# Two-layer differential attention, gated linear attention and convolutional gated feed-forward network

A Trainium2 kernel in raw Bass, and a series of changes to it. Each change is traced through the code, then its result is given.

The residual tiles `x` stay in SBUF while every compute engine runs its own `Fori(0, L)` loop over two layers, each a stream of weight units for the mixer, the output projection and the feed-forward part. The sync queue loads each unit into one of two `raw` slots, the scalar engine copies it to `w_hi`, the GpSimd engine subtracts to get `w_lo`, and the tensor engine forms each weight product from three matmuls of high and low parts. Projections, head norm sums and gated linear attention share a ring of four PSUM banks; attention scores, transposes and attention outputs use `sc_ps`, `t_ps` and `o_ps`. The scalar engine evaluates Ln, Exp, Square and Silu, and the vector engine drains PSUM and applies norms, masks and state updates. Ordering between engines comes from semaphores, most of them counted with thresholds `layer * each + k`. A ring bank is taken after the count in `FREED` for the use four places earlier or, for the first four uses of a layer, after a count of `h_lo_ready`.

## The inputs

The reference program's inputs, by name, type and shape:

~~~text
x: float32 [1, 512, 1024]
norm1_g: float32 [2, 1024]
w_in: float32 [2, 1024, 3088]
gla_w_gk_up: float32 [2, 16, 256]
gla_b_gk: float32 [2, 256]
gla_norm_g: float32 [2, 128]
diff_q_norm_g: float32 [2, 64]
diff_k_norm_g: float32 [2, 64]
diff_lam_q1: float32 [2, 64]
diff_lam_k1: float32 [2, 64]
diff_lam_q2: float32 [2, 64]
diff_lam_k2: float32 [2, 64]
diff_sub_g: float32 [2, 128]
w_out: float32 [2, 1024, 1024]
norm2_g: float32 [2, 1024]
ffn_w_up: float32 [2, 1024, 5632]
ffn_conv_w: float32 [2, 3, 5632]
ffn_conv_b: float32 [2, 5632]
ffn_w_down: float32 [2, 2816, 1024]
~~~

## The kernel

This version passes the check below. Parts that the changes do not touch are left out, as marked.

~~~python
from contextlib import ExitStack
import concourse.bass as bass
import numpy as np
from concourse import mybir
F32 = mybir.dt.float32
F32R = mybir.dt.float32r
ALU = mybir.AluOpType
ACT = mybir.ActivationFunctionType
AX_X = mybir.AxisListType.X
P = 128
D = 1024
T = 512
L = 2
CHUNK = 64
EPS = 1e-6
KT = D // P
TT = T // P
NC = T // CHUNK
H = 4
DK = 64
DV = 128
DH = 64
RANK = 16
TAU = 16.0
FF = 2816
FT = FF // P
IN_SPLITS = (H * DK, H * DK, H * DV, H * DV, RANK, 2 * H * DH, 2 * H * DH, H * DV)
AHEAD = 3
RAW = 2
SLOTS = 4
DOWN_BLOCKS = (8, 8, 6)
NEG = -1.0e30
MIXER_UNITS = [("dv", 0), ("dv", 1), ("dv", 2), ("dv", 3), ("q", 0), ("k", 0), ("q", 1), ("k", 1),
               ("gk", 0), ("gk", 1), ("q", 2), ("k", 2), ("gv", 0), ("gv", 1), ("gv", 2), ("gv", 3),
               ("q", 3), ("k", 3), ("gq", 0), ("gq", 1), ("r", 0), ("r", 1), ("r", 2), ("r", 3)]
U_OUT = len(MIXER_UNITS)
U_UP = U_OUT + KT
U_DOWN = U_UP + 2 * FT
UNITS = U_DOWN + 3 * KT
assert UNITS % SLOTS == 0 and U_OUT % SLOTS == 0 and U_UP % SLOTS == 0 and U_DOWN % SLOTS == 0
UNIT_OF = {x: u for u, x in enumerate(MIXER_UNITS)}
PARTS = [[(0, 0), (1, 128)], [(2, 0)], [(3, 0)]]
STEPS = [(h, part) for h in range(H) for part in range(len(PARTS))]
SCORES_AT = [7, 8, 9, 10, 11, 12, 13, 14, 15, 19, 20, 21]
STEP_AT = {u: t for t, u in enumerate(SCORES_AT)}
SUMS = [("q0", 5), ("k0", 6), ("q1", 7), ("k1", 8), ("q2", 11), ("k2", 12), ("d0", 12), ("d1", 15),
        ("q3", 17), ("k3", 18), ("d2", 18), ("g0", 21), ("g1", 21), ("g2", 22), ("g3", 22), ("d3", 23)]
SUM_OF = {name: e for e, (name, _) in enumerate(SUMS)}
HEADS_LEAVE = [("d0", 11), ("d1", 14), ("d2", 17), ("g0", 20), ("g1", 20), ("g2", 21), ("g3", 21), ("d3", 23)]
OUT_ORDER = ["d0", "d1", "d2", "g0", "g1", "d3", "g2", "g3"]
OUT_TILE = {**{f"g{h}": h for h in range(H)}, **{f"d{h}": H + h for h in range(H)}}
# ... lines 52 to 76 left out
def ring_of_banks():
    uses = []
    for u, (kind, n) in enumerate(MIXER_UNITS):
        if kind in ("dv", "gk", "gv"):
            if n % 2 == 0:
                uses += [(kind, n), (kind, n + 1)]
        else:
            uses.append((kind, n))
        uses += [x for x in small_items(u) if x[0] in ("rtok", "low", "z", "sum", "suf", "dec", "kv", "go")]
    assert len(uses) % 4 == 0
    return uses
RING = ring_of_banks()
RING_AT = {x: n for n, x in enumerate(RING)}
C_N1 = 0
C_N2 = C_N1 + (L + 1) * KT
C_CONV = C_N2 + L * KT
C_GG = C_CONV + L * 4 * 2 * FT
C_SUB = C_GG + L
C_QG = C_SUB + L
C_KG = C_QG + L
C_LAMQ = C_KG + L
C_LAMK = C_LAMQ + 2 * L
N_PARAMS = C_LAMK + 2 * L
C_IDENT, C_BLOCKS, C_LATER, C_ONES = 0, P, 2 * P, 3 * P
C_HALVES = 4 * P
C_EPS = C_HALVES + 2
C_LAMINIT = C_EPS + 1
C_ONEMINUS = C_LAMINIT + L
N_CONSTS = C_ONEMINUS + L
def trunk(nc, x_in, units, low_in, gk_up_in, params_in, consts_in, out):
    with ExitStack() as ctx:
# ... lines 108 to 110 left out
        def place(name, shape, dt=F32, where=None):
            size = 4 * int(np.prod(shape[1:]))
            t = nc.alloc_sbuf_tensor_at(name, shape, dt, offset=at[0] if where is None else where)
            if where is None:
                at[0] += size + -size % 32
            return t
# ... lines 117 to 136 left out
        state = place("state", [P, NC, 2, DV], F32, b0 + 16384)
        probs = place("probs", [P, 2, T], F32, b0 + 24576)
        at_c = at[0]
        u_buf = place("u_buf", [P, SLOTS, T + 2])
        c_buf = place("c_buf", [P, SLOTS, T])
        a_buf = place("a_buf", [P, 2, T], F32, at_c)
        aT = place("aT", [P, 2, T], F32, at_c + 4096)
        sq = place("sq", [P, 2, T], F32, at_c + 8192)
        rs = place("rs", [P, 2, T], F32, at_c + 12288)
        rbc = place("rbc", [P, T])
        acc = place("acc", [P, T])
        sqx = place("sqx", [P, T])
        low_raw = place("low_raw", [P, L, KT * RANK])
        params = place("params", [P, N_PARAMS])
        consts = place("consts", [P, N_CONSTS])
        gk_up = place("gk_up", [RANK + 1, L, H * DK])
        rtok = place("rtok", [P, TT])
        neg_lam = place("neg_lam", [P, L])
        sub_g = place("sub_g", [P, L])
# ... lines 156 to 160 left out
        p_sum = place("p_sum", [P, 2, 4])
        p_rec = place("p_rec", [P, 2, 4])
        p_lam = place("p_lam", [P, 2, 2])
        decay = place("decay", [P, 2, NC])
        assert at[0] <= nc.sbuf_usable_end, (at[0], nc.sbuf_usable_end)
        low_hi = act_lo[:, 6, 0:KT * RANK]
        low_lo = act_lo[:, 7, 0:KT * RANK]
        gk_up_now = act_hi_f32[0:RANK + 1, 4, 0:H * DK]
        low_t = act_hi_f32[0:RANK + 1, 5, :]
        newton = act_lo_f32[:, 0:2, :]
        gate_tmp = act_hi_f32[:, 6:8, :]
        kd_tmp = act_hi_f32[:, 6:8, :]
        ident = consts[:, C_IDENT:C_IDENT + P]
        same_map = consts[:, C_BLOCKS:C_BLOCKS + P]
        later = consts[:, C_LATER:C_LATER + P]
        ones = consts[:, C_ONES:C_ONES + P]
        halves = consts[:, C_HALVES:C_HALVES + 2]
        eps = consts[:, C_EPS:C_EPS + 1]
        one = consts[:, C_ONES:C_ONES + 1]
        bank = [ctx.enter_context(nc.psum_tensor(f"bank{b}", [P, T], F32)) for b in range(4)]
        sc_ps = ctx.enter_context(nc.psum_tensor("sc_ps", [P, 2, T], F32))
        t_ps = ctx.enter_context(nc.psum_tensor("t_ps", [P, T], F32))
        o_ps = ctx.enter_context(nc.psum_tensor("o_ps", [P, T], F32))
        class Count:
            def __init__(self, name, each):
                self.sem, self.each = ctx.enter_context(nc.semaphore(name)), each
            def by(self, layer, k):
                return layer * self.each + k
        def sem(name):
            return ctx.enter_context(nc.semaphore(name))
        x_landed = [sem(f"x_landed{m}") for m in range(KT)]
        consts_landed = sem("consts_landed")
        raw_landed = [sem(f"raw_landed{s}") for s in range(RAW)]
        lam_prod_ready, lam_summed, lam_exp_ready = sem("lam_prod_ready"), sem("lam_summed"), sem("lam_exp_ready")
        lam_steps = sem("lam_steps")
        stored = sem("stored")
        hi_ready = Count("hi_ready", UNITS)
        lo_ready = Count("lo_ready", UNITS)
        unit_done = Count("unit_done", UNITS)
        x_ready = Count("x_ready", 2 * KT)
        h_hi_ready = Count("h_hi_ready", 2 * KT)
        h_lo_ready = Count("h_lo_ready", 2 * KT)
        sqx_ready = Count("sqx_ready", 2 * KT)
        acc_zeroed = Count("acc_zeroed", 2)
# ... lines 205 to 211 left out
        gv_ready = Count("gv_ready", 2 * TT)
        qk_raw = Count("qk_raw", 2 * H)
        qk_ready = Count("qk_ready", 2 * H)
        gq_ready = Count("gq_ready", 2)
        rg_ready = Count("rg_ready", H)
        squared = Count("squared", len(SUMS))
        summed = Count("summed", len(SUMS))
        ln_done = Count("ln_done", len(SUMS))
        rs_ready = Count("rs_ready", len(SUMS))
        rs_squared = Count("rs_squared", 2 * H)
        newton_product = Count("newton_product", 2 * H)
        newton_factor = Count("newton_factor", 2 * H)
        qk_scaled = Count("qk_scaled", 2 * H)
        o_copied = Count("o_copied", 2 * H)
        o_normed = Count("o_normed", 2 * H)
        gated = Count("gated", H)
        silu_done = Count("silu_done", H)
        o_hi_ready = Count("o_hi_ready", 2 * H)
        o_lo_ready = Count("o_lo_ready", 2 * H)
        n_steps = len(STEPS)
        scores_done = Count("scores_done", n_steps)
        masked = Count("masked", n_steps)
# ... lines 234 to 258 left out
        pads_zeroed = Count("pads_zeroed", 1)
        u_ready = Count("u_ready", 2 * FT)
        tap2_done = Count("tap2_done", 2 * FT)
        tap1_done = Count("tap1_done", 2 * FT)
        conv_done = Count("conv_done", 2 * FT)
        gate_ready = Count("gate_ready", FT)
        product_ready = Count("product_ready", FT)
        act_hi_ready = Count("act_hi_ready", FT)
        act_lo_ready = Count("act_lo_ready", FT)
        qk_sums = [e for e, (name, _) in enumerate(SUMS) if name[0] in "qk"]
        o_sums = [e for e, (name, _) in enumerate(SUMS) if name[0] in "dg"]
        FREED = {}
        for kind, n in RING:
            FREED[kind, n] = {
                "dv": lambda n: (v_ready, TT * (n // 2) + 2 * (n % 2) + 2), "gk": lambda n: (gk_ready, 2 * n + 2),
                "gv": lambda n: (gv_ready, TT * (n // 2) + 2 * (n % 2) + 2),
                "q": lambda n: (qk_raw, 2 * n + 1), "k": lambda n: (qk_raw, 2 * n + 2),
                "gq": lambda n: (gq_ready, n + 1), "r": lambda n: (rg_ready, n + 1),
                "rtok": lambda n: (ln_tokens, 2), "low": lambda n: (low_ready, 1),
                "z": lambda n: (la_ready, n + 1), "suf": lambda n: (kd_ready, n + 1),
                "dec": lambda n: (decay_ready, n + 1), "kv": lambda n: (state_ready, n + 1),
                "sum": lambda n: (newton_product, qk_sums.index(n) + 1) if n in qk_sums else (ln_done, n + 1),
                "go": lambda n: (squared, SUM_OF[f"g{n}"] + 1),
            }[kind](n)
        RS_USED = {**{e: (qk_ready, k + 1) for k, e in enumerate(qk_sums)},
                   **{e: (o_normed, k + 1) for k, e in enumerate(o_sums)}}
        def freed(n):
            return (h_lo_ready, 4 + n + 1) if n < 4 else FREED[RING[n - 4]]
        def take_bank(layer, use):
            n = RING_AT[use]
            last_use, k = freed(n)
            nc.tensor.wait_ge(last_use.sem, last_use.by(layer, k))
            return bank[n % 4]
        def take_two(layer, use):
            n = RING_AT[use]
            (a, k), (b, j) = freed(n), freed(n + 1)
            if a is not b:
                nc.tensor.wait_ge(a.sem, a.by(layer, k))
            nc.tensor.wait_ge(b.sem, b.by(layer, j))
        def bank_of(use):
            return bank[RING_AT[use] % 4]
        def head_slot(name):
            return OUT_TILE[name]
# ... lines 302 to 304 left out
            def load(n, s):
                sp.dma_start(raw[:, s, :], units[n]).then_inc(raw_landed[s], 16)
# ... lines 307 to 319 left out
        def _(pool):
            def split_lo(layer, u0, s):
                slot = s % SLOTS
                pool.wait_ge(hi_ready.sem, hi_ready.by(layer, u0 + s + 1))
                nc.gpsimd.tensor_tensor(w_lo[:, slot, :], raw[:, slot % RAW, :], w_hi[:, slot, :].bitcast(F32),
                                        ALU.subtract).then_inc(lo_ready.sem, 1)
            def add_square(layer, k, zeroed):
                pool.wait_ge(sqx_ready.sem, sqx_ready.by(layer, k + 1))
                pool.wait_ge(acc_zeroed.sem, acc_zeroed.by(layer, zeroed))
                pool.wait_ge(acc_added.sem, acc_added.by(layer, k))
                nc.gpsimd.tensor_tensor(acc[:, :], acc[:, :], sqx[:, :], ALU.add).then_inc(acc_added.sem, 1)
            for n in range(AHEAD):
                split_lo(0, 0, n)
# ... lines 333 to 351 left out
        def _(act):
            def activate(*args, **kw):
                return nc.scalar.activation(*args, **kw)
            def split_hi(layer, u0, s):
                slot = s % SLOTS
                act.wait_ge(raw_landed[slot % RAW],
                            layer * (UNITS // RAW * 16) + u0 * (16 // RAW) + (s // RAW + 1) * 16)
                if not (isinstance(layer, int) and layer * UNITS + u0 + s < SLOTS):
                    act.wait_ge(unit_done.sem, unit_done.by(layer, u0 + (s - SLOTS + 1)))
                activate(w_hi[:, slot, :], raw[:, slot % RAW, :], ACT.Copy).then_inc(hi_ready.sem, 1)
            def normed_tile(layer, k, m, g_col):
                act.wait_ge(acc_added.sem, acc_added.by(layer, k))
                activate(h_hi[:, m, :], x[:, m, :], ACT.Copy, scale=params[:, bass.ds(g_col, 1)]).then_inc(h_hi_ready.sem, 1)
                activate(sqx[:, :], x[:, m, :], ACT.Square).then_inc(sqx_ready.sem, 1)
            def rsqrt_mean(layer, which, dst, src, width):
                act.wait_ge(tokens_summed.sem, tokens_summed.by(layer, which + 1))
                activate(dst, src, ACT.Ln, scale=1.0 / width, bias=eps).then_inc(ln_tokens.sem, 1)
                act.wait_ge(ln_tokens.sem, ln_tokens.by(layer, which + 1))
                activate(dst, dst, ACT.Exp, scale=-0.5).then_inc(r_ready.sem, 1)
            def exp_and_ln():
                nc.scalar.preload_act_table_set("natural_log_exp_and_others")
            exp_and_ln()
            for dst, src in ((consts[:, :], consts_in), (params[:, :], params_in), (gk_up[:, :, :], gk_up_in),
                             (low_raw[:, :, :], low_in)):
                act.dma_start(dst, src).then_inc(consts_landed, 16)
            for m in range(KT):
                act.dma_start(x[:, m, :], x_in[m]).then_inc(x_landed[m], 16)
            for n in range(AHEAD):
                split_hi(0, 0, n)
            act.wait_ge(consts_landed, 64)
            for m in range(KT):
                act.wait_ge(x_landed[m], 16)
                normed_tile(0, m, m, C_N1 + m)
            act.wait_ge(lam_summed, 1)
            activate(lam_exp[:, :], t_ps[:, 0:2 * L], ACT.Exp).then_inc(lam_exp_ready, 1)
            def square_qk(layer, name):
                e = SUM_OF[name]
                j = 2 * int(name[1]) + (name[0] == "k")
                act.wait_ge(qk_raw.sem, qk_raw.by(layer, j + 1))
                if e >= 2:
                    act.wait_ge(summed.sem, summed.by(layer, e - 1))
                activate(sq[:, e % 2, :], qk[:, j, :], ACT.Square).then_inc(squared.sem, 1)
            def copy_and_square_head(layer, name):
                e, h = SUM_OF[name], int(name[1])
                if name[0] == "d":
                    act.wait_ge(pv_done.sem, pv_done.by(layer, len(PARTS) * (h + 1)))
                    src, dst, scale = o_ps, act_lo_f32[:, head_slot(name), :], 1.0
                else:
                    act.wait_ge(go_done.sem, go_done.by(layer, h + 1))
                    src, dst, scale = bank_of(("go", h)), act_hi_f32[:, head_slot(name), :], DK ** -0.5
                activate(dst, src[:, :], ACT.Copy, scale=scale).then_inc(o_copied.sem, 1)
                if e >= 2:
                    act.wait_ge(summed.sem, summed.by(layer, e - 1))
                activate(sq[:, e % 2, :], src[:, :], ACT.Square, scale=scale).then_inc(squared.sem, 1)
            def rsqrt_sum(layer, e):
                name = SUMS[e][0]
                width = DH if name[0] in "qk" else DV
                act.wait_ge(summed.sem, summed.by(layer, e + 1))
                if e >= 2:
                    last_use, k = RS_USED[e - 2]
                    act.wait_ge(last_use.sem, last_use.by(layer, k))
                activate(rs[:, e % 2, :], bank_of(("sum", e))[:, :], ACT.Ln, scale=1.0 / width, bias=eps)\
                    .then_inc(ln_done.sem, 1)
                act.wait_ge(ln_done.sem, ln_done.by(layer, e + 1))
                activate(rs[:, e % 2, :], rs[:, e % 2, :], ACT.Exp, scale=-0.5).then_inc(rs_ready.sem, 1)
                if e in qk_sums:
                    k = qk_sums.index(e)
                    act.wait_ge(rs_ready.sem, rs_ready.by(layer, e + 1))
                    if k >= 2:
                        act.wait_ge(qk_ready.sem, qk_ready.by(layer, k - 1))
                    activate(newton[:, k % 2, :], rs[:, e % 2, :], ACT.Square).then_inc(rs_squared.sem, 1)
            def exps(layer, t):
                h, part = STEPS[t]
                act.wait_ge(neg_max_ready.sem, neg_max_ready.by(layer, t + 1))
                if t >= 1:
                    act.wait_ge(a_ready.sem, a_ready.by(layer, t))
                for b, (i, c0) in enumerate(PARTS[part]):
                    n = (i + 1) * P
                    for j in range(2):
                        last = activate(probs[:, j, c0:c0 + n], sc_ps[:, j, c0:c0 + n], ACT.Exp,
                                        bias=neg_mx[:, t % 2, 2 * b + j:2 * b + j + 1], scale=DH ** -0.5,
                                        accum_out=p_sum[:, t % 2, 2 * b + j:2 * b + j + 1])
                last.then_inc(probs_ready.sem, 1)
            def copy_aT(layer, t):
                n = sum(i + 1 for i, _ in PARTS[STEPS[t][1]]) * P
                act.wait_ge(transposed.sem, transposed.by(layer, t + 1))
                if t >= 2:
                    act.wait_ge(pv_done.sem, pv_done.by(layer, t - 1))
                activate(aT[:, t % 2, 0:n], t_ps[:, 0:n], ACT.Copy).then_inc(aT_ready.sem, 1)
            def gate_logs(layer, p):
                tmp = gate_tmp[:, p, :]
                act.wait_ge(z_done.sem, z_done.by(layer, p + 1))
                activate(tmp, bank_of(("z", p))[:, :], ACT.Abs).then_inc(z_abs.sem, 1)
                act.wait_ge(z_abs.sem, z_abs.by(layer, p + 1))
                activate(tmp, tmp, ACT.Exp, scale=-1.0).then_inc(z_exp.sem, 1)
                act.wait_ge(z_exp.sem, z_exp.by(layer, p + 1))
                activate(tmp, tmp, ACT.Ln, bias=one).then_inc(z_log.sem, 1)
            def key_decays(layer, p):
                act.wait_ge(suffix_done.sem, suffix_done.by(layer, p + 1))
                act.wait_ge(la_ready.sem, la_ready.by(layer, p + 1))
                activate(kd_tmp[:, p, :], bank_of(("suf", p))[:, :], ACT.Exp, scale=1.0 / TAU).then_inc(kd_ready.sem, 1)
            def chunk_decays(layer, p):
                act.wait_ge(decay_done.sem, decay_done.by(layer, p + 1))
                activate(decay[:, p, :], bank_of(("dec", p))[:, 0:NC], ACT.Exp, scale=1.0 / TAU)\
                    .then_inc(decay_ready.sem, 1)
            def silu_r(layer, h):
                act.wait_ge(rg_ready.sem, rg_ready.by(layer, h + 1))
                r = act_lo_f32[:, head_slot(f"g{h}"), :]
                activate(r, r, ACT.Silu).then_inc(silu_done.sem, 1)
            def head_hi(layer, name, count, value):
                k = OUT_ORDER.index(name)
                act.wait_ge(count.sem, count.by(layer, value))
                slot = head_slot(name)
                activate(act_hi[:, slot, :], act_lo_f32[:, slot, :], ACT.Copy).then_inc(o_hi_ready.sem, 1)
            with act.Fori(0, L) as layer:
                for u, (kind, n) in enumerate(MIXER_UNITS):
                    split_hi(layer, 0, u + AHEAD)
                    if u - 1 in STEP_AT:
                        copy_aT(layer, STEP_AT[u - 1])
                    if u == 0:
                        rsqrt_mean(layer, 0, rbc[:, :], o_ps[:, :], D)
                        rsqrt_mean(layer, 1, rtok[:, :], bank_of(("rtok", 0))[:, 0:TT], D)
                    if kind in ("q", "k"):
                        square_qk(layer, f"{kind}{n}")
                    for name, at_unit in HEADS_LEAVE:
                        if at_unit == u:
                            copy_and_square_head(layer, name)
                    for e, (name, at_unit) in enumerate(SUMS):
                        if at_unit == u:
                            rsqrt_sum(layer, e)
                    if u in STEP_AT:
# ... lines 483 to 515 left out
                def conv_col(tap, i, s):
                    return layer * (4 * 2 * FT) + i * 2 + (C_CONV + tap * 2 * FT + s // 2 + (s % 2) * FT)
                def up_stage(i, s, first):
# ... lines 519 to 526 left out
                    if s % 2 == 1:
                        act.wait_ge(conv_done.sem, conv_done.by(layer, n))
                        activate(c_buf[:, s - 1, :], c_buf[:, s - 1, :], ACT.Silu).then_inc(gate_ready.sem, 1)
                    elif s > 0 or not first:
                        hi_of_product(i * 2 + (s // 2 - 1), (s - 1) % SLOTS)
                def hi_of_product(j, s):
                    act.wait_ge(product_ready.sem, product_ready.by(layer, j + 1))
                    activate(act_hi[:, j, :], c_buf[:, s, :], ACT.Copy).then_inc(act_hi_ready.sem, 1)
                exp_and_ln()
                rsqrt_mean(layer, 2, rbc[:, :], o_ps[:, :], D)
# ... lines 537 to 554 left out
        def _(dve):
            def tt(out_, a, b, op):
                return nc.vector.tensor_tensor(out_, a, b, op)
            def stt(out_, a, scalar, b, op0, op1):
                return nc.vector.scalar_tensor_tensor(out=out_, in0=a, scalar=scalar, in1=b, op0=op0, op1=op1)
            def normed_lo(layer, k, m, g_col):
                dve.wait_ge(h_hi_ready.sem, h_hi_ready.by(layer, k + 1))
                stt(h_lo[:, m, :], x[:, m, :], params[:, bass.ds(g_col, 1)], h_hi[:, m, :].bitcast(F32),
                    ALU.mult, ALU.subtract).then_inc(h_lo_ready.sem, 1)
# ... lines 564 to 574 left out
            stt(neg_lam[:, :], lam_diff[:, :], -1.0, consts[:, C_LAMINIT:C_LAMINIT + L], ALU.mult, ALU.subtract)\
                .then_inc(lam_steps, 1)
            dve.wait_ge(lam_steps, 3)
            def prepare_layer(layer):
                low = low_raw[:, layer, :]
                nc.vector.tensor_copy(low_hi, low).then_inc(layer_ready.sem, 1)
                nc.vector.tensor_copy(gk_up_now, gk_up[:, layer, :]).then_inc(layer_ready.sem, 1)
                nc.vector.memset(low_t, 1.0).then_inc(layer_ready.sem, 1)
                dve.wait_ge(layer_ready.sem, layer_ready.by(layer, 3))
                tt(low_lo, low, low_hi.bitcast(F32), ALU.subtract).then_inc(layer_ready.sem, 1)
            def leave_psum(layer, u):
                kind, n = MIXER_UNITS[u]
                dve.wait_ge(unit_done.sem, unit_done.by(layer, u + 1))
                if kind in ("dv", "gv", "gk"):
                    if n % 2 == 1:
                        g = n // 2
                        dve.wait_ge(r_ready.sem, r_ready.by(layer, 2))
                        for t in range(TT):
                            src = bank_of((kind, 2 * g + t // 2))[:, t % 2 * 256:t % 2 * 256 + 256]
                            dst, count = {"dv": (vd[:, t, g * 256:g * 256 + 256], v_ready),
                                          "gv": (vg[:, t, g * 256:g * 256 + 256], gv_ready),
                                          "gk": (kg[:, t // 2, t % 2 * 256:t % 2 * 256 + 256], gk_ready)}[kind]
                            nc.vector.tensor_scalar(dst, src, rtok[:, t:t + 1], None, ALU.mult).then_inc(count.sem, 1)
                    return
                dst, count = {"q": (qk[:, 2 * n, :], qk_raw), "k": (qk[:, 2 * n + 1, :], qk_raw),
                              "gq": (gq[:, n % 2, :], gq_ready),
                              "r": (act_lo_f32[:, head_slot(f"g{n}"), :], rg_ready)}[kind]
                dve.wait_ge(r_ready.sem, r_ready.by(layer, 1))
                tt(dst, bank_of((kind, n))[:, :], rbc[:, :], ALU.mult).then_inc(count.sem, 1)
            def maxima(layer, t):
                h, part = STEPS[t]
# ... lines 606 to 620 left out
            def combine(layer, t):
                h, part = STEPS[t]
                blocks = PARTS[part]
                n = len(blocks)
                dve.wait_ge(probs_ready.sem, probs_ready.by(layer, t + 1))
                nc.vector.reciprocal(p_rec[:, t % 2, 0:2 * n], p_sum[:, t % 2, 0:2 * n]).then_inc(rec_ready.sem, 1)
                dve.wait_ge(rec_ready.sem, rec_ready.by(layer, t + 1))
                odd = p_rec[:, t % 2, 0:2 * n].rearrange("p (b j) -> p b j", j=2)[:, :, 1]
# ... lines 629 to 644 left out
            def apply_norm(layer, e):
                name = SUMS[e][0]
                h = int(name[1])
                if name[0] in "qk":
                    t, g, count = (qk[:, 2 * h + (name[0] == "k"), :],
                                   params[:, bass.ds(layer + (C_QG if name[0] == "q" else C_KG), 1)], qk_ready)
                elif name[0] == "d":
                    t, g, count = act_lo_f32[:, head_slot(name), :], sub_g[:, bass.ds(layer, 1)], o_normed
                else:
                    t, g, count = act_hi_f32[:, head_slot(name), :], params[:, bass.ds(layer + C_GG, 1)], o_normed
                dve.wait_ge(rs_ready.sem, rs_ready.by(layer, e + 1))
                if name[0] in "dg":
                    stt(t, t, g, rs[:, e % 2, :], ALU.mult, ALU.mult).then_inc(count.sem, 1)
                    return
                k = qk_sums.index(e) + 1
                stt(t, t, g, rs[:, e % 2, :], ALU.mult, ALU.mult).then_inc(qk_scaled.sem, 1)
                dve.wait_ge(rs_squared.sem, rs_squared.by(layer, k))
                step = newton[:, (k - 1) % 2, :]
                stt(step, bank_of(("sum", e))[:, :], DH * EPS, step, ALU.add, ALU.mult)\
                    .then_inc(newton_product.sem, 1)
                dve.wait_ge(newton_product.sem, newton_product.by(layer, k))
                nc.vector.tensor_scalar(step, step, -0.5 / DH, 1.5, ALU.mult, ALU.add)\
                    .then_inc(newton_factor.sem, 1)
                dve.wait_ge(qk_scaled.sem, qk_scaled.by(layer, k))
                dve.wait_ge(newton_factor.sem, newton_factor.by(layer, k))
                tt(t, t, step, ALU.mult).then_inc(count.sem, 1)
            def log_gates(layer, p):
                dve.wait_ge(z_log.sem, z_log.by(layer, p + 1))
                stt(la[:, p, :], bank_of(("z", p))[:, :], 0.0, gate_tmp[:, p, :], ALU.min, ALU.subtract)\
                    .then_inc(la_ready.sem, 1)
            def decay_keys(layer, p):
                dve.wait_ge(kd_ready.sem, kd_ready.by(layer, p + 1))
                dve.wait_ge(gk_ready.sem, gk_ready.by(layer, TT))
                tt(kg[:, p, :], kg[:, p, :], kd_tmp[:, p, :], ALU.mult).then_inc(k_decayed.sem, 1)
            def next_state(layer, c):
                dve.wait_ge(kv_done.sem, kv_done.by(layer, c + 1))
# ... lines 681 to 694 left out
            def gate_head(layer, h):
                slot = head_slot(f"g{h}")
                dve.wait_ge(silu_done.sem, silu_done.by(layer, h + 1))
                dve.wait_ge(o_normed.sem, o_normed.by(layer, RS_USED[SUM_OF[f"g{h}"]][1]))
                tt(act_lo_f32[:, slot, :], act_lo_f32[:, slot, :], act_hi_f32[:, slot, :], ALU.mult)\
                    .then_inc(gated.sem, 1)
            def head_lo(layer, name):
                slot = head_slot(name)
                dve.wait_ge(o_hi_ready.sem, o_hi_ready.by(layer, OUT_ORDER.index(name) + 1))
                tt(act_lo[:, slot, :], act_lo_f32[:, slot, :], act_hi[:, slot, :].bitcast(F32), ALU.subtract)\
                    .then_inc(o_lo_ready.sem, 1)
            with dve.Fori(0, L) as layer:
# ... lines 707 to 743 left out
                dve.wait_ge(tokens_summed.sem, tokens_summed.by(layer, 2))
                nc.vector.memset(acc[:, :], 0.0).then_inc(acc_zeroed.sem, 1)
                with dve.Fori(0, KT // SLOTS) as i:
                    for s in range(SLOTS):
                        m = i * SLOTS + s
                        dve.wait_ge(unit_done.sem, unit_done.by(layer, i * SLOTS + (U_OUT + s + 1)))
                        tt(x[:, m, :], x[:, m, :], bank[s][:, :], ALU.add).then_inc(x_ready.sem, 1)
                        dve.wait_ge(x_ready.sem, x_ready.by(layer, m + 1))
                        normed_lo(layer, m + KT, m, layer * KT + i * SLOTS + (C_N2 + s))
# ... lines 753 to 755 left out
                def conv_col(tap, i, s):
                    return layer * (4 * 2 * FT) + i * 2 + (C_CONV + tap * 2 * FT + s // 2 + (s % 2) * FT)
                def convolve(i, s):
                    n = i * SLOTS + s
                    dve.wait_ge(tap2_done.sem, tap2_done.by(layer, n + 1))
                    stt(c_buf[:, s, :], u_buf[:, s, 1:T + 1], params[:, bass.ds(conv_col(1, i, s), 1)], c_buf[:, s, :],
                        ALU.mult, ALU.add).then_inc(tap1_done.sem, 1)
                    dve.wait_ge(tap1_done.sem, tap1_done.by(layer, n + 1))
                    stt(c_buf[:, s, :], u_buf[:, s, 0:T], params[:, bass.ds(conv_col(0, i, s), 1)], c_buf[:, s, :],
                        ALU.mult, ALU.add).then_inc(conv_done.sem, 1)
                def product(j, n, s):
                    dve.wait_ge(gate_ready.sem, gate_ready.by(layer, j + 1))
                    dve.wait_ge(conv_done.sem, conv_done.by(layer, n + 1))
                    tt(c_buf[:, s, :], c_buf[:, s, :], c_buf[:, s - 1, :], ALU.mult).then_inc(product_ready.sem, 1)
                def lo_of_product(j, s):
                    dve.wait_ge(act_hi_ready.sem, act_hi_ready.by(layer, j + 1))
                    tt(act_lo[:, j, :], c_buf[:, s, :], act_hi[:, j, :].bitcast(F32), ALU.subtract)\
                        .then_inc(act_lo_ready.sem, 1)
# ... lines 774 to 797 left out
                dve.wait_ge(tokens_summed.sem, tokens_summed.by(layer, 3))
                nc.vector.memset(acc[:, :], 0.0).then_inc(acc_zeroed.sem, 1)
                with dve.Fori(0, KT // SLOTS) as i:
                    for s in range(SLOTS):
                        m = i * SLOTS + s
                        dve.wait_ge(unit_done.sem, unit_done.by(layer, i * (3 * SLOTS) + (U_DOWN + 3 * (s + 1))))
                        tt(x[:, m, :], x[:, m, :], bank[s][:, :], ALU.add).then_inc(x_ready.sem, 1)
                        dve.wait_ge(x_ready.sem, x_ready.by(layer, m + KT + 1))
                        normed_lo(layer, m + 2 * KT, m, layer * KT + i * SLOTS + (C_N1 + KT + s))
        @block.tensor
        def _(pe):
            def mm(out_, lhsT, rhs, start, stop, **kw):
                return nc.tensor.matmul(out_, lhsT, rhs, start=start, stop=stop, **kw)
            def three(out_, hi, lo, rhs_hi, rhs_lo, start, stop, **kw):
                mm(out_, hi, rhs_hi, start, False, **kw)
                mm(out_, lo, rhs_hi, False, False, **kw)
                return mm(out_, hi, rhs_lo, False, stop, **kw)
            def weights(s, k):
                return w_hi[:, s, k * P:(k + 1) * P], w_lo[:, s, k * P:(k + 1) * P]
            def middle(layer, u):
                if u - 2 in STEP_AT:
                    values(layer, STEP_AT[u - 2])
            def rows_tile(layer, u):
                kind, n = MIXER_UNITS[u]
                s = u % SLOTS
                pe.wait_ge(lo_ready.sem, lo_ready.by(layer, u + 1))
                b = take_bank(layer, (kind, n))
                for k in range(KT):
                    if k == KT // 2:
                        middle(layer, u)
                    last = three(b[:, :], *weights(s, k), h_hi[:, k, :], h_lo[:, k, :], k == 0, k == KT - 1)
                last.then_inc(unit_done.sem, 1)
# ... lines 830 to 851 left out
            def sum_tokens(layer, added):
                pe.wait_ge(acc_added.sem, acc_added.by(layer, added))
                mm(o_ps[:, :], ones, acc[:, :], True, True).then_inc(tokens_summed.sem, 1)
            def scores(layer, t):
                h, part = STEPS[t]
                pe.wait_ge(qk_ready.sem, qk_ready.by(layer, 2 * h + 2))
                pe.wait_ge(probs_ready.sem, probs_ready.by(layer, t))
                for i, c0 in PARTS[part]:
                    for j in range(2):
                        rows = slice(j * DH, (j + 1) * DH)
                        last = mm(sc_ps[:, j, c0:c0 + (i + 1) * P], qk[rows, 2 * h, i * P:(i + 1) * P],
                                  qk[rows, 2 * h + 1, 0:(i + 1) * P], True, True)
                last.then_inc(scores_done.sem, 1)
            def transposes(layer, t):
                pe.wait_ge(a_ready.sem, a_ready.by(layer, t + 1))
                pe.wait_ge(aT_ready.sem, aT_ready.by(layer, t))
                n = 0
                for i, c0 in PARTS[STEPS[t][1]]:
                    for j in range(i + 1):
                        last = nc.tensor.transpose(t_ps[:, n * P:(n + 1) * P],
                                                   a_buf[:, t % 2, c0 + j * P:c0 + (j + 1) * P], ident)
                        n += 1
                last.then_inc(transposed.sem, 1)
            def values(layer, t):
                h, part = STEPS[t]
                pe.wait_ge(aT_ready.sem, aT_ready.by(layer, t + 1))
                pe.wait_ge(v_ready.sem, v_ready.by(layer, 2 * TT))
                if part == 0:
                    if h == 0:
# ... lines 881 to 886 left out
                        last = mm(o_ps[:, i * P:(i + 1) * P], vd[:, j, h * DV:(h + 1) * DV],
                                  aT[:, t % 2, n * P:(n + 1) * P], j == 0, j == i)
                        n += 1
                last.then_inc(pv_done.sem, 1)
            def small(layer, kind, n):
                if kind == "ss":
                    pe.wait_ge(ln_tokens.sem, ln_tokens.by(layer, 0))
                    sum_tokens(layer, KT)
                elif kind == "rtok":
                    b = take_bank(layer, ("rtok", 0))
                    for t in range(TT):
                        last = mm(b[:, t:t + 1], acc[:, t * P:(t + 1) * P], ones[:, 0:1], True, True)
                    last.then_inc(tokens_summed.sem, 1)
                elif kind == "T":
                    transposes(layer, n)
                elif kind == "scores":
                    scores(layer, n)
                elif kind == "sum":
                    b = take_bank(layer, ("sum", n))
                    pe.wait_ge(squared.sem, squared.by(layer, n + 1))
                    m = same_map if SUMS[n][0][0] in "qk" else ones
                    mm(b[:, :], m, sq[:, n % 2, :], True, True).then_inc(summed.sem, 1)
                elif kind == "low":
                    b = take_bank(layer, ("low", 0))
# ... lines 911 to 923 left out
                elif kind == "suf":
                    b = take_bank(layer, ("suf", n))
                    pe.wait_ge(la_ready.sem, la_ready.by(layer, n + 1))
                    mm(b[:, :], later, la[:, n, :], True, True).then_inc(suffix_done.sem, 1)
                elif kind == "dec":
                    b = take_bank(layer, ("dec", n))
# ... lines 930 to 934 left out
                elif kind == "kv":
                    b = take_bank(layer, ("kv", n))
                    pe.wait_ge(k_decayed.sem, k_decayed.by(layer, 2))
                    pe.wait_ge(gv_ready.sem, gv_ready.by(layer, 2 * TT))
                    t, rows = n // 2, slice(n % 2 * CHUNK, (n % 2 + 1) * CHUNK)
                    for a in range(2):
# ... lines 941 to 944 left out
                elif kind == "go":
# ... lines 946 to 952 left out
                    last.then_inc(go_done.sem, 1)
            pe.wait_ge(consts_landed, 64)
            pe.wait_ge(lam_prod_ready, 1)
            mm(t_ps[:, 0:2 * L], ones, lam_prod[:, :], True, True).then_inc(lam_summed, 1)
            pe.wait_ge(lam_exp_ready, 1)
            with pe.Fori(0, L) as layer:
                for u in range(U_OUT):
# ... lines 960 to 978 left out
                def up_unit(i, s, first):
                    pe.wait_ge(lo_ready.sem, lo_ready.by(layer, i * SLOTS + (U_UP + s + 1)))
                    free = 2 * KT - SLOTS + s + 1
                    if first and s > 0:
                        pe.wait_ge(h_lo_ready.sem, h_lo_ready.by(layer, free))
                    if not first:
                        pe.wait_ge(u_ready.sem, u_ready.by(layer, i * SLOTS + (s - SLOTS + 1)))
                    for k in range(KT):
                        if first and s == 0:
                            pe.wait_ge(h_lo_ready.sem, h_lo_ready.by(layer, max(KT + k + 1, free)))
                        last = three(bank[s][:, :], *weights(s, k), h_hi[:, k, :], h_lo[:, k, :], k == 0, k == KT - 1)
                    last.then_inc(unit_done.sem, 1)
# ... lines 991 to 1016 left out
    def columns(w, c0):
        return w[:, c0:c0 + P].reshape(-1, P, P).transpose(1, 0, 2).reshape(P, -1)
# ... lines 1019 to 1040 left out
def columns_of_params(inputs):
    def tiles(a):
        return a.reshape(-1, P).T
    cols = [tiles(inputs["norm1_g"]), np.zeros((P, KT), np.float32), tiles(inputs["norm2_g"])]
    for layer in range(L):
        cols += [tiles(inputs["ffn_conv_w"][layer]), tiles(inputs["ffn_conv_b"][layer])]
    cols += [tiles(inputs["gla_norm_g"]), tiles(inputs["diff_sub_g"])]
    cols += [np.tile(inputs[k].T, (2, 1)) for k in ("diff_q_norm_g", "diff_k_norm_g")]
    cols += [np.pad(inputs[k].T, ((0, P - DH), (0, 0))) for k in ("diff_lam_q1", "diff_lam_q2", "diff_lam_k1", "diff_lam_k2")]
    return np.concatenate(cols, axis=1)
def constants():
    row, col = np.arange(P)[:, None], np.arange(P)[None, :]
    same = row // CHUNK == col // CHUNK
    init = [0.8 - 0.6 * float(np.exp(-0.3 * layer)) for layer in range(L)]
    cols = [row == col, same, same & (row > col), np.ones((P, P)), row // CHUNK == np.arange(2)[None, :],
            np.full((P, 1), EPS), np.tile([init], (P, 1)), np.tile([[1.0 - v for v in init]], (P, 1))]
    return np.concatenate([np.asarray(c, np.float32) for c in cols], axis=1)
def kernel(**inputs):
# ... lines 1059 to 1069 left out
    args = [nc.dram_tensor(k, v.shape, mybir.dt.from_np(v.dtype), kind="ExternalInput").ap() for k, v in arrays.items()]
    args.append(nc.dram_tensor("out_x", (KT, P, T), F32, kind="ExternalOutput").ap())
# ... lines 1072 to 1075 left out
~~~

## The check

Each version is built for the chip and then run in the instruction-level simulator with its race detector on. The run must end, and the outputs must be finite and agree with the reference within bounds. A version can fail by a data race (a PSUM bank conflict among them), a semaphore race, a deadlock, NaN or inf, wrong values, a read of memory that it has not written, or a refusal by the build. The simulator fills memory that was never written with NaN and refuses most reads of bytes that still belong to an earlier tile.

## Change 1, to the kernel above

~~~diff
--- before.py
+++ after.py
@@ -167,7 +167,6 @@
         low_lo = act_lo[:, 7, 0:KT * RANK]
         gk_up_now = act_hi_f32[0:RANK + 1, 4, 0:H * DK]
         low_t = act_hi_f32[0:RANK + 1, 5, :]
-        newton = act_lo_f32[:, 0:2, :]
         gate_tmp = act_hi_f32[:, 6:8, :]
         kd_tmp = act_hi_f32[:, 6:8, :]
         ident = consts[:, C_IDENT:C_IDENT + P]
@@ -218,10 +217,6 @@
         summed = Count("summed", len(SUMS))
         ln_done = Count("ln_done", len(SUMS))
         rs_ready = Count("rs_ready", len(SUMS))
-        rs_squared = Count("rs_squared", 2 * H)
-        newton_product = Count("newton_product", 2 * H)
-        newton_factor = Count("newton_factor", 2 * H)
-        qk_scaled = Count("qk_scaled", 2 * H)
         o_copied = Count("o_copied", 2 * H)
         o_normed = Count("o_normed", 2 * H)
         gated = Count("gated", H)
@@ -265,8 +260,6 @@
         product_ready = Count("product_ready", FT)
         act_hi_ready = Count("act_hi_ready", FT)
         act_lo_ready = Count("act_lo_ready", FT)
-        qk_sums = [e for e, (name, _) in enumerate(SUMS) if name[0] in "qk"]
-        o_sums = [e for e, (name, _) in enumerate(SUMS) if name[0] in "dg"]
         FREED = {}
         for kind, n in RING:
             FREED[kind, n] = {
@@ -277,9 +270,11 @@
                 "rtok": lambda n: (ln_tokens, 2), "low": lambda n: (low_ready, 1),
                 "z": lambda n: (la_ready, n + 1), "suf": lambda n: (kd_ready, n + 1),
                 "dec": lambda n: (decay_ready, n + 1), "kv": lambda n: (state_ready, n + 1),
-                "sum": lambda n: (newton_product, qk_sums.index(n) + 1) if n in qk_sums else (ln_done, n + 1),
+                "sum": lambda n: (ln_done, n + 1),
                 "go": lambda n: (squared, SUM_OF[f"g{n}"] + 1),
             }[kind](n)
+        qk_sums = [e for e, (name, _) in enumerate(SUMS) if name[0] in "qk"]
+        o_sums = [e for e, (name, _) in enumerate(SUMS) if name[0] in "dg"]
         RS_USED = {**{e: (qk_ready, k + 1) for k, e in enumerate(qk_sums)},
                    **{e: (o_normed, k + 1) for k, e in enumerate(o_sums)}}
         def freed(n):
@@ -414,12 +409,6 @@
                     .then_inc(ln_done.sem, 1)
                 act.wait_ge(ln_done.sem, ln_done.by(layer, e + 1))
                 activate(rs[:, e % 2, :], rs[:, e % 2, :], ACT.Exp, scale=-0.5).then_inc(rs_ready.sem, 1)
-                if e in qk_sums:
-                    k = qk_sums.index(e)
-                    act.wait_ge(rs_ready.sem, rs_ready.by(layer, e + 1))
-                    if k >= 2:
-                        act.wait_ge(qk_ready.sem, qk_ready.by(layer, k - 1))
-                    activate(newton[:, k % 2, :], rs[:, e % 2, :], ACT.Square).then_inc(rs_squared.sem, 1)
             def exps(layer, t):
                 h, part = STEPS[t]
                 act.wait_ge(neg_max_ready.sem, neg_max_ready.by(layer, t + 1))
@@ -653,21 +642,7 @@
                 else:
                     t, g, count = act_hi_f32[:, head_slot(name), :], params[:, bass.ds(layer + C_GG, 1)], o_normed
                 dve.wait_ge(rs_ready.sem, rs_ready.by(layer, e + 1))
-                if name[0] in "dg":
-                    stt(t, t, g, rs[:, e % 2, :], ALU.mult, ALU.mult).then_inc(count.sem, 1)
-                    return
-                k = qk_sums.index(e) + 1
-                stt(t, t, g, rs[:, e % 2, :], ALU.mult, ALU.mult).then_inc(qk_scaled.sem, 1)
-                dve.wait_ge(rs_squared.sem, rs_squared.by(layer, k))
-                step = newton[:, (k - 1) % 2, :]
-                stt(step, bank_of(("sum", e))[:, :], DH * EPS, step, ALU.add, ALU.mult)\
-                    .then_inc(newton_product.sem, 1)
-                dve.wait_ge(newton_product.sem, newton_product.by(layer, k))
-                nc.vector.tensor_scalar(step, step, -0.5 / DH, 1.5, ALU.mult, ALU.add)\
-                    .then_inc(newton_factor.sem, 1)
-                dve.wait_ge(qk_scaled.sem, qk_scaled.by(layer, k))
-                dve.wait_ge(newton_factor.sem, newton_factor.by(layer, k))
-                tt(t, t, step, ALU.mult).then_inc(count.sem, 1)
+                stt(t, t, g, rs[:, e % 2, :], ALU.mult, ALU.mult).then_inc(count.sem, 1)
             def log_gates(layer, p):
                 dve.wait_ge(z_log.sem, z_log.by(layer, p + 1))
                 stt(la[:, p, :], bank_of(("z", p))[:, :], 0.0, gate_tmp[:, p, :], ALU.min, ALU.subtract)\
~~~

The change removes the Newton refinement of the q and k norms, with its buffer and semaphores, so one `stt` scales each tile and increments `qk_ready`, and a `sum` bank is freed by `ln_done`. Two things are to be checked: whether the Ln activation in `rsqrt_sum` is the last reader of each `sum` bank, and whether `rs` from Ln and Exp alone keeps the outputs within bounds.

In `rsqrt_sum` the Ln activation reads `bank_of(("sum", e))`, writes `rs[:, e % 2, :]` and increments `ln_done`; the Exp then works on `rs` in place. The second reader was the `stt` with `DH * EPS`, which the diff deletes. The remaining `stt(t, t, g, rs[:, e % 2, :], ALU.mult, ALU.mult)` has no bank operand. `rsqrt_sum` runs in ascending `e`, so `ln_done` at n + 1 marks the last read of sum n, and the next user of the bank waits for that count.

That `stt` waits for `rs_ready` and raises `qk_ready` once for each of eight tiles. `RS_USED` holds the Ln of e + 2 until then, and `scores` asks for 2h + 2.

On values, `rs` is exp(-0.5 ln(S/64 + EPS)), already the reciprocal root. The deleted factor 1.5 - 0.5(S/64 + EPS)rs² equals 1 apart from the error of `rs`. The Trainium skill's page "ScalarE: Activation LUTs" measures Exp within 165 ULP on [1, 2) and computes 187 over [-10, 10], about 2e-5. `rbc`, `rtok` and the d and g norms use unrefined Ln and Exp already, so q and k now have the precision of those terms.

Verdict: it passes the check.

Result: the version passed the check.

## Change 2, to the kernel above

~~~diff
--- before.py
+++ after.py
@@ -865,6 +865,8 @@
             def transposes(layer, t):
                 pe.wait_ge(a_ready.sem, a_ready.by(layer, t + 1))
                 pe.wait_ge(aT_ready.sem, aT_ready.by(layer, t))
+                if t == 0:
+                    pe.wait_ge(lam_exp_ready, 1)
                 n = 0
                 for i, c0 in PARTS[STEPS[t][1]]:
                     for j in range(i + 1):
@@ -893,9 +895,9 @@
                     pe.wait_ge(ln_tokens.sem, ln_tokens.by(layer, 0))
                     sum_tokens(layer, KT)
                 elif kind == "rtok":
-                    b = take_bank(layer, ("rtok", 0))
+                    pe.wait_ge(probs_ready.sem, probs_ready.by(layer, 0))
                     for t in range(TT):
-                        last = mm(b[:, t:t + 1], acc[:, t * P:(t + 1) * P], ones[:, 0:1], True, True)
+                        last = mm(sc_ps[:, 0, t:t + 1], acc[:, t * P:(t + 1) * P], ones[:, 0:1], True, True)
                     last.then_inc(tokens_summed.sem, 1)
                 elif kind == "T":
                     transposes(layer, n)
~~~

The change sends the `rtok` matmuls to `sc_ps` instead of a ring bank, behind a `probs_ready` wait, and makes the first transposes wait for `lam_exp_ready`. Two things are to be checked: whether the second `rsqrt_mean` reads the PSUM columns that the `rtok` matmuls write, and whether `scores` writes `sc_ps` only after the `rtok` values there have been read.

`rsqrt_mean(layer, 1, rtok[:, :], bank_of(("rtok", 0))[:, 0:TT], D)` is untouched and reads a ring bank. The `rtok` matmuls now write four columns of `sc_ps[:, 0, :]` and raise `tokens_summed` to 2, which lets that read go. Ring places 0 and 1 are dv 0 and dv 1. From place 4 on, a use stands behind `v_ready`, which `leave_psum` gives only after `r_ready` 2, the result of this very `rsqrt_mean`. So `rtok` holds place 2 or 3, the first use of `bank[2]` or `bank[3]`.

The next user of that bank, four places on, waits for the `FREED` entry `(ln_tokens, 2)`, which the Ln itself raises. The prologue matmul writes `t_ps`. In layer 0 the Ln therefore reads a bank that nobody has written.

`scores` waits for `qk_ready` 2, which needs `rsqrt_sum` at units 5 and 6. The scalar queue is strict FIFO, so those follow the `u == 0` read. The order holds, but it protects `sc_ps` columns that no `rsqrt_mean` reads. The run stops at the ring bank.

Verdict: it reads memory that it has not written, or goes out of bounds.

Result: the version read memory that it had not written, or went out of bounds.

~~~text
RuntimeError: Attempt to read data for psum tensor bank2 (id: 3) accessed memory that's uninitialized
~~~

## Change 3, to the kernel above

~~~diff
--- before.py
+++ after.py
@@ -382,6 +382,13 @@
             for m in range(KT):
                 act.wait_ge(x_landed[m], 16)
                 normed_tile(0, m, m, C_N1 + m)
+                if m in (0, 3):
+                    split_hi(0, 0, m // 3)
+                if m == 1:
+                    for dst, src in ((consts[:, :], consts_in), (low_raw[:, :, :], low_in), (gk_up[:, :, :], gk_up_in)):
+                        act.dma_start(dst, src).then_inc(consts_landed, 16)
+            split_hi(0, 0, 2)
+            act.wait_ge(consts_landed, 48)
             act.wait_ge(lam_summed, 1)
             activate(lam_exp[:, :], t_ps[:, 0:2 * L], ACT.Exp).then_inc(lam_exp_ready, 1)
             def square_qk(layer, name):
@@ -470,7 +477,7 @@
                         copy_aT(layer, STEP_AT[u - 1])
                     if u == 0:
                         rsqrt_mean(layer, 0, rbc[:, :], o_ps[:, :], D)
-                        rsqrt_mean(layer, 1, rtok[:, :], bank_of(("rtok", 0))[:, 0:TT], D)
+                        rsqrt_mean(layer, 1, rtok[:, :], sc_ps[:, 0, 0:TT], D)
                     if kind in ("q", "k"):
                         square_qk(layer, f"{kind}{n}")
                     for name, at_unit in HEADS_LEAVE:
~~~

The change adds three `split_hi` calls, three constant loads and a `consts_landed` wait around the first `normed_tile` loop, and reads the `rtok` sums from `sc_ps`. Two things are to be checked: whether the tensor engine has written `sc_ps[:, 0, 0:TT]` when `rsqrt_mean` reads it, and whether each `hi_ready` increment still stands for exactly one weight unit, given the calls already in the prologue.

The tensor engine puts the `rtok` sums in `take_bank(layer, ("rtok", 0))`, while the read now names `sc_ps[:, 0, 0:TT]`, which `scores` fills only after `qk_ready`. This fault comes second: the read needs `tokens_summed`, and the tensor engine's loop starts after `lam_exp_ready`, behind all the added calls.

The prologue already runs `split_hi(0, 0, n)` for n = 0, 1, 2, so `hi_ready` stands at 3. Its third call waits for `raw_landed[0]` at 32: unit 2 has replaced unit 0 in `raw[:, 0, :]`. The added `split_hi(0, 0, 0)` asks for 16, long met, and reads that slot again; the added `split_hi(0, 0, 2)` reads it once more. Their increments are counts 4 and 6, which belong to units 3 and 5.

Unit 4 loads into the same slot. Unit 2's own readers end at `hi_ready` 3 and `lo_ready` 3. The added reads have no count of their own, so the DMA writes `raw[:, 0, :]` unordered against them.

Verdict: it fails with a data race.

Result: the version failed with a data race.

~~~text
RaceCondition: Single-core race (core 0)
WRITE(raw_52) without proper synchronization with prior op READ(raw_52) which is Activation instruction #18, but this WRITE is only synchronized with Activation instructions through #15. The current op is SDMA packets on HWDGE queue of SP (qSPDynamicHW) engines 0,1,2,3,4,5,6,7,8,9,10,11,12,13,14,15 (#4 on engine 0).
Prior Instruction I-482 : ACT Activation wait:S[raw_landed0]>=16 out=[dt.float32r@w_hi_53_set:[[4096, 128], [1, 1024]]] in=[dt.float32@raw_52_set:[[2048, 128], [1, 1024]], 0, 1, 0] func=ActivationFunctionType.Copy  update:S[hi_ready]++1
[cut]
~~~
